# A change to a kernel

A Trainium2 kernel in Tile for eight cores. Each change is traced through the code before it is run; then its result is given, and at the end why.

## The inputs

From the reference program:

~~~python
D_MODEL = 1024
BATCH = 1
SEQ = 512
DEPTH = 1
DEC_BATCH = 1
DEC_SEQ = 512
PAST_LEN = 128
N_HEADS = 8
N_KV_HEADS = 2
Q_GROUP = N_HEADS // N_KV_HEADS
HEAD_DIM = 64
WINDOW = 128
ATTN_BLOCK = 128
ATTN_WIDTH = N_HEADS * HEAD_DIM
KV_WIDTH = N_KV_HEADS * HEAD_DIM
N_FOURIER_GROUPS = 8
FOURIER_GROUP_DIM = 64
FOURIER_WIDTH = N_FOURIER_GROUPS * FOURIER_GROUP_DIM
N_BRANCHES = 2
IN_WIDTH = FOURIER_WIDTH + ATTN_WIDTH + 2 * KV_WIDTH + N_BRANCHES * D_MODEL
PEER_HEADS = 8
PEER_NKEYS = 128
PEER_N_EXPERTS = PEER_NKEYS * PEER_NKEYS
PEER_TOPK = 16
PEER_KEY_DIM = 128
PEER_CHUNK = 128
PLE_DIM = 256
DEEPNORM_ALPHA = (2 * DEPTH) ** 0.25
DEEPNORM_BETA = (8 * DEPTH) ** -0.25
LN_EPS = 1e-5
NEG_INF = -1e30
kernel_name = 'hybrid_fnet_swa_peer_encoder'
_drawn_inputs = setup_float32
def setup_float32(seed: int = 0) -> dict:
    key = jax.random.key(0)
    ks = jax.random.split(key, 24)
    f32 = jnp.float32
    def nrm(k, shape, scale):
        return jax.random.normal(k, shape, f32) * scale
    return {
        'x_prompt': nrm(ks[0], (BATCH, SEQ, D_MODEL), 1.0),
        'x_sample': nrm(ks[1], (DEC_BATCH, DEC_SEQ, D_MODEL), 1.0),
        'p_prompt': nrm(ks[2], (DEPTH, BATCH, SEQ, PLE_DIM), 1.0),
        'p_sample': nrm(ks[3], (DEPTH, DEC_BATCH, DEC_SEQ, PLE_DIM), 1.0),
        'emb_ln_g': 1.0 + nrm(ks[4], (D_MODEL,), 0.02),
        'emb_ln_b': nrm(ks[5], (D_MODEL,), 0.02),
        'w_in': nrm(ks[6], (DEPTH, D_MODEL, IN_WIDTH), D_MODEL ** -0.5),
        'attn_sink': nrm(ks[7], (DEPTH, N_HEADS), 1.0),
        'w_fourier_out': nrm(ks[8], (DEPTH, FOURIER_WIDTH, D_MODEL), FOURIER_WIDTH ** -0.5),
        'w_attn_out': nrm(ks[9], (DEPTH, ATTN_WIDTH, D_MODEL), ATTN_WIDTH ** -0.5),
        'w_out': nrm(ks[10], (DEPTH, D_MODEL, D_MODEL), DEEPNORM_BETA * D_MODEL ** -0.5),
        'ln1_g': 1.0 + nrm(ks[11], (DEPTH, D_MODEL), 0.02),
        'ln1_b': nrm(ks[12], (DEPTH, D_MODEL), 0.02),
        'peer_w_q': nrm(ks[13], (DEPTH, D_MODEL, PEER_HEADS * 2 * PEER_KEY_DIM), D_MODEL ** -0.5),
        'peer_keys': nrm(ks[14], (DEPTH, PEER_HEADS, 2, PEER_NKEYS, PEER_KEY_DIM), PEER_KEY_DIM ** -0.5),
        'peer_u': nrm(ks[15], (DEPTH, PEER_N_EXPERTS, D_MODEL), D_MODEL ** -0.5),
        'peer_v': nrm(ks[16], (DEPTH, PEER_N_EXPERTS, D_MODEL), DEEPNORM_BETA),
        'ple_w_gate': nrm(ks[17], (DEPTH, D_MODEL, D_MODEL), D_MODEL ** -0.5),
        'ple_w_proj': nrm(ks[18], (DEPTH, PLE_DIM, D_MODEL), DEEPNORM_BETA * PLE_DIM ** -0.5),
        'ln2_g': 1.0 + nrm(ks[19], (DEPTH, D_MODEL), 0.02),
        'ln2_b': nrm(ks[20], (DEPTH, D_MODEL), 0.02),
    }
def setup_float32(seed=0):
    import zlib
    import numpy as np
    out = dict(_drawn_inputs(seed))
    spreads = {}
    factors = {'attn_sink': 6.114, 'ln2_g': 2.835, 'ln2_b': 2.949}
    for name, (base, spread) in spreads.items():
        noise = np.random.default_rng([zlib.crc32(name.encode()), seed]).standard_normal(out[name].shape)
        drawn = base * np.exp(spread * noise) if base else spread * noise
        out[name] = __import__('jax').numpy.asarray(drawn.astype(out[name].dtype))
    for name, factor in factors.items():
        out[name] = (out[name] * factor).astype(out[name].dtype)
    return out
def setup_inputs():
    return {k: jnp.asarray(v).astype(jnp.bfloat16) for k, v in setup_float32(0).items()}
~~~

## The kernel

This version passes the check below. Lines that stand in the diff are not repeated here, as marked.

~~~python
import numpy as np
import ml_dtypes
from concourse import mybir, bass
from concourse.kernels.custom_comms import mesh
BF = mybir.dt.bfloat16
F32 = mybir.dt.float32
I32 = mybir.dt.int32
AF = mybir.ActivationFunctionType
ALU = mybir.AluOpType
AX = mybir.AxisListType
RG = [list(range(8))]
ALPHA = 2 ** 0.25
# ... lines 13 to 18 stand in the diff
def _consts():
    bf = ml_dtypes.bfloat16
    S = 512
    n = np.arange(S)
    dft = np.zeros((4, 128, 4, 256), np.float64)
    csum = np.zeros((4, 128, 1), np.float32)
    dist = np.zeros((4, 128, 384), np.float64)
    for b in range(4):
        t = 128 * b + np.arange(128)
        for j in range(4):
            s = ((b + j) % 4) * 128 + np.arange(128)
            ang = 2 * np.pi * ((s[:, None] * t[None, :]) % S) / S
            dft[b, :, j, :128] = np.cos(ang) / np.sqrt(S)
            dft[b, :, j, 128:] = np.sin(ang) / np.sqrt(S)
        if b == 0:
            csum[b] = np.sqrt(S)
        rel = np.arange(128)[:, None] + 128 - np.arange(384)[None, :]
        kpos = (b - 1) * 128 + np.arange(384)[None, :]
        ok = (np.abs(rel) <= 128) & (kpos >= 0) & (kpos < S)
        dist[b] = np.where(ok, -np.abs(rel), -1e30)
    m = np.arange(64)
    ang = 2 * np.pi * np.outer(m, m) / 64
    cd = np.zeros((128, 128))
    sd = np.zeros((128, 128))
    for g in range(2):
        cd[g * 64:(g + 1) * 64, g * 64:(g + 1) * 64] = np.cos(ang) / 8
        sd[g * 64:(g + 1) * 64, g * 64:(g + 1) * 64] = -np.sin(ang) / 8
    eye = np.eye(128)
    slope = np.concatenate([eye * 2.0 ** -(h + 1) for h in range(NH)], axis=1)
# ... lines 48 to 63 stand in the diff
    with ExitStack() as st:
        pp = st.enter_context(tc.sbuf_pool(name="pp", bufs=1))
        psm = st.enter_context(tc.psum_pool(name="psm", bufs=6))
        pst = st.enter_context(tc.psum_pool(name="pst", bufs=2))
        def mm():
            return psm.tile([128, 512], F32, name="mm", tag="mm")
        def tr():
            return pst.tile([128, 1024], BF, name="tr", tag="tr")
        pack = pp.tile([128, 1536], BF, name="pack")
        ident = pack[:, 0:128]
        cdm = pack[:, 128:256]
# ... lines 75 to 81 stand in the diff
        g2 = pp.tile([128, 2, 1024], BF, name="g2")
        lnT = pp.tile([128, 32], F32, name="lnT")
        es = ExitStack()
        pa = es.enter_context(tc.sbuf_pool(name="pa", bufs=1))
        xs = [pa.tile([128, 1024], BF, name=f"xs{j}") for j in range(4)]
# ... lines 87 to 102 stand in the diff
            SC.dma_start(out=lnrow[8 * i:8 * i + 8, :], in_=ins[nme].rearrange("(k p) -> k p", p=128))
        for i, nme in enumerate(("ln1_g", "ln1_b")):
            SC.dma_start(out=lnrow[16 + 8 * i:24 + 8 * i, :], in_=ins[nme][0].rearrange("(k p) -> k p", p=128))
        w_in = ins["w_in"][0].rearrange("(k p) c -> p k c", p=128)
        slot1 = lambda nm: pp.tile([128, 16384], BF, name=nm, tag="slot1")
        slot2 = lambda nm: pp.tile([128, 10240], BF, name=nm, tag="slot2")
        slot3 = lambda nm: pp.tile([128, 16384], BF, name=nm, tag="slot3")
# ... lines 110 to 157 stand in the diff
        gT, bT, g1T, b1T = lnT[:, 0:8], lnT[:, 8:16], lnT[:, 16:24], lnT[:, 24:32]
        xT = {}
        for j in (0, 1, 3):
            pt = tr()
            for k in range(8):
                PE.transpose(pt[:, k * 128:(k + 1) * 128], xn[j][:, k * 128:(k + 1) * 128], ident)
            t = pa.tile([128, 8, 128], BF, name=f"xT{j}")
            for k in range(8):
                if k % 2:
                    V.tensor_scalar(out=t[:, k, :], in0=pt[:, k * 128:(k + 1) * 128], scalar1=gT[:, k:k + 1], scalar2=bT[:, k:k + 1], op0=ALU.mult, op1=ALU.add)
# ... lines 168 to 195 stand in the diff
            for k in range(8):
                PE.matmul(ps[:, c * 128:(c + 1) * 128], lhsT=wqkv[:, k, c * 128:(c + 1) * 128], rhs=xT[0][:, k, :], start=(k == 0), stop=(k == 7))
        SC.activation(out=qT[:].rearrange("p a b -> p (a b)"), in_=ps[:], func=AF.Copy, scale=0.125)
        kT = pa.tile([128, 2, 384], BF, name="kT")
        ps = mm()
        for s, j in enumerate((3, 0, 1)):
            for k in range(8):
                PE.matmul(ps[:, s * 128:(s + 1) * 128], lhsT=wqkv[:, k, 512:640], rhs=xT[j][:, k, :], start=(k == 0), stop=(k == 7))
        for kv in range(2):
            for hf in range(2):
                (V.tensor_copy if hf else SC.copy)(out=kT[hf * 64:hf * 64 + 64, kv, :], in_=ps[kv * 64:kv * 64 + 64, 0:384])
        vt = pa.tile([128, 3, 128], BF, name="vt")
        ps = mm()
        for s, j in enumerate((3, 0, 1)):
            for k in range(8):
                PE.matmul(ps[:, s * 128:(s + 1) * 128], lhsT=xT[j][:, k, :], rhs=wqkv[:, k, 640:768], start=(k == 0), stop=(k == 7))
        V.tensor_copy(vt[:].rearrange("p a b -> p (a b)"), ps[:, 0:384])
        psO = mm()
        rsum = pa.tile([128, 8], F32, name="rsum")
        negm = pa.tile([128, 8], F32, name="negm")
        mx = pa.tile([128, 8], F32, name="mx")
        for h in range(NH):
            c, half, kv = h // 2, h % 2, h // 4
            pr = slice(half * 64, half * 64 + 64)
            ps = mm()
            PE.matmul(ps[:, 0:384], lhsT=qT[pr, c, :], rhs=kT[pr, kv, :], start=True, stop=False)
            PE.matmul(ps[:, 0:384], lhsT=pack[:, 512 + h * 128:512 + (h + 1) * 128], rhs=dist[:], start=False, stop=True)
            V.tensor_reduce(out=mx[:, h:h + 1], in_=ps[:, 0:384], axis=AX.X, op=ALU.max)
            V.tensor_scalar(out=negm[:, h:h + 1], in0=mx[:, h:h + 1], scalar1=sink[:, h:h + 1], scalar2=-1.0, op0=ALU.max, op1=ALU.mult)
            pe_ = pa.tile([128, 384], BF, name=f"pexp{h % 2}")
            SC.activation(out=pe_[:], in_=ps[:, 0:384], func=AF.Exp, bias=negm[:, h:h + 1], accum_out=rsum[:, h:h + 1])
            pt = tr()
            for s in range(3):
                PE.transpose(pt[:, s * 128:(s + 1) * 128], pe_[:, s * 128:(s + 1) * 128], ident)
            pTt = pa.tile([128, 384], BF, name=f"pTt{h % 2}")
            nc.any.tensor_copy(pTt[:], pt[:, 0:384])
            for s in range(3):
                PE.matmul(psO[:, h * 64:(h + 1) * 64], lhsT=pTt[:, s * 128:(s + 1) * 128], rhs=vt[:, s, kv * 64:kv * 64 + 64], start=(s == 0), stop=(s == 2))
        es_ = pa.tile([128, 8], F32, name="es_")
        V.tensor_tensor(out=es_[:], in0=sink[:], in1=negm[:], op=ALU.add)
        SC.activation(out=es_[:], in_=es_[:], func=AF.Exp)
        V.tensor_tensor(out=es_[:], in0=es_[:], in1=rsum[:], op=ALU.add)
        V.reciprocal(es_[:], es_[:])
        ob = pa.tile([128, 8, 64], BF, name="ob")
        V.tensor_tensor(out=ob[:], in0=psO[:].rearrange("p (h d) -> p h d", h=8), in1=es_[:].unsqueeze(2).to_broadcast([128, 8, 64]), op=ALU.mult)
        pt = tr()
# ... lines 242 to 254 stand in the diff
            cs = slice(c * 512, (c + 1) * 512)
# ... lines 256 to 266 stand in the diff
        for k in range(8):
# ... lines 268 to 275 stand in the diff
            ps = mm()
            for k in range(8):
                PE.matmul(ps[:], lhsT=mgT[:, k, :], rhs=wout[:, k, cs], start=(k == 0), stop=(k == 7))
            V.scalar_tensor_tensor(out=y1[:, cs], in0=xr[:, cs], scalar=ALPHA, in1=ps[:], op0=ALU.mult, op1=ALU.add)
        rs1 = layer_stats(y1, "y1")
        xn1 = pa.tile([128, 1024], BF, name="xn1", tag="mg")
        V.tensor_scalar(out=xn1[:], in0=y1[:], scalar1=rs1[:, 0:1], scalar2=rs1[:, 1:2], op0=ALU.mult, op1=ALU.add)
        pt = tr()
        for k in range(8):
            PE.transpose(pt[:, k * 128:(k + 1) * 128], xn1[:, k * 128:(k + 1) * 128], ident)
        for k in range(8):
            if k % 2:
                V.tensor_scalar(out=x1T[:, k, :], in0=pt[:, k * 128:(k + 1) * 128], scalar1=g1T[:, k:k + 1], scalar2=b1T[:, k:k + 1], op0=ALU.mult, op1=ALU.add)
            else:
                SC.activation(out=x1T[:, k, :], in_=pt[:, k * 128:(k + 1) * 128], func=AF.Identity, scale=g1T[:, k:k + 1], bias=b1T[:, k:k + 1])
        mesh.tile_mesh_allgather_device(tc, xall[:], x1T[:], "R p k t -> S p R k t", replica_groups=RG)
        GP.tensor_tensor(out=base[:], in0=xn1[:], in1=gb[:, 2, :], op=ALU.mult)
        GP.tensor_tensor(out=base[:], in0=base[:], in1=gb[:, 3, :], op=ALU.add)
# ... lines 294 to 302 stand in the diff
            SY.dma_start(out=wq[:, :, c * 512:(c + 1) * 512], in_=pq[:, :, c * 512:(c + 1) * 512])
        kd = ins["peer_keys"][0].rearrange("h q n d -> n (h q) d")
        ply = slot2("ply")
        plg = ply[:, 0:8192].rearrange("p (k c) -> p k c", k=8)
        plp = ply[:, 8192:10240].rearrange("p (k c) -> p k c", k=2)
        keysT = pb.tile([128, 16, 128], BF, name="keysT")
        for c in range(2):
            pt = tr()
            kt = pb.tile([128, 1024], BF, name="kt", tag="unat", bufs=3)
            SY.dma_start(out=kt[:].rearrange("p (l d) -> p l d", l=8), in_=kd[:, c * 8:(c + 1) * 8, :])
# ... lines 313 to 331 stand in the diff
        qh = tk[:, 8192:10240].rearrange("p (a b) -> p a b", a=16)
        ql = tk[:, 10240:12288].rearrange("p (a b) -> p a b", a=16)
        msk = pb.tile([128, 2], I32, name="msk")
        V.memset(msk[:, 0:1], -128)
        V.memset(msk[:, 1:2], -16384)
        for c4 in range(4):
            ps = mm()
            for c in range(4):
                for k in range(8):
                    PE.matmul(ps[:, c * 128:(c + 1) * 128], lhsT=wq[:, k, (c4 * 4 + c) * 128:(c4 * 4 + c + 1) * 128], rhs=x1T[:, k, :], start=(k == 0), stop=(k == 7))
            SC.copy(out=qh[:, c4 * 4:(c4 + 1) * 4, :].rearrange("p a b -> p (a b)"), in_=ps[:])
            V.tensor_tensor(out=ql[:, c4 * 4:(c4 + 1) * 4, :].rearrange("p a b -> p (a b)"), in0=ps[:], in1=qh[:, c4 * 4:(c4 + 1) * 4, :].rearrange("p a b -> p (a b)"), op=ALU.subtract)
            ps2 = mm()
            for c in range(4):
                PE.matmul(ps2[:, c * 128:(c + 1) * 128], lhsT=qh[:, c4 * 4 + c, :], rhs=keysT[:, c4 * 4 + c, :], start=True, stop=False)
                PE.matmul(ps2[:, c * 128:(c + 1) * 128], lhsT=ql[:, c4 * 4 + c, :], rhs=keysT[:, c4 * 4 + c, :], start=False, stop=True)
            V.scalar_tensor_tensor(out=pk[:, c4 * 4:(c4 + 1) * 4, :].bitcast(I32), in0=ps2[:].rearrange("p (a b) -> p a b", a=4).bitcast(I32), scalar=msk[:, 0:1],
                                   in1=iotai[:].unsqueeze(1).to_broadcast([128, 4, 128]), op0=ALU.bitwise_and, op1=ALU.bitwise_or)
        tkv = lambda off, n, a: tk[:, off:off + 2 * n].bitcast(F32).rearrange("p (a b) -> p a b", a=a)
        t16 = pb.tile([128, 8, 2, 16], F32, name="t16")
        for l in range(16):
            h, p_ = l // 2, l % 2
            V.max(out=t16[:, h, p_, 0:8], in_=pk[:, l, :])
            V.match_replace(out=pk2[:, l, :], in_to_replace=t16[:, h, p_, 0:8], in_values=pk[:, l, :], imm_value=-3.0e38)
            V.max(out=t16[:, h, p_, 8:16], in_=pk2[:, l, :])
        i1s = pb.tile([128, 8, 16], I32, name="i1s")
        i2s = pb.tile([128, 8, 16], I32, name="i2s")
        V.tensor_scalar(out=i1s[:], in0=t16[:, :, 0, :].bitcast(I32), scalar1=127, scalar2=7, op0=ALU.bitwise_and, op1=ALU.logical_shift_left)
        V.tensor_scalar(out=i2s[:], in0=t16[:, :, 1, :].bitcast(I32), scalar1=127, scalar2=None, op0=ALU.bitwise_and)
        td = tkv(15488, 256, 16)
        tf = t16[:].rearrange("p h q k -> p (h q) k")
        V.tensor_tensor(out=td, in0=tf, in1=tf[:, :, 0:1].to_broadcast([128, 16, 16]), op=ALU.subtract)
        tdv = td.rearrange("p (h q) k -> p h q k", q=2)
        V.tensor_scalar(out=tdv[:, :, 1, :], in0=tdv[:, :, 1, :], scalar1=-SHIFT, scalar2=None, op0=ALU.add)
        cand = tkv(12288, 400, 8)
        cidx = tkv(13088, 400, 8).bitcast(I32)
        groups = []
        off = 0
        for a, nb in ((0, 16), (1, 8), (2, 5), (3, 4), (4, 3)):
            groups.append((off, slice(a, a + 1), slice(0, nb), nb))
            off += nb
        groups.append((off, slice(5, 16), slice(0, 1), 11))
        off += 11
        groups.append((off, slice(5, 8), slice(1, 2), 3))
        for off, sa, sb, n in groups:
            os_ = slice(off, off + n)
            V.tensor_tensor(out=cand[:, :, os_], in0=tdv[:, :, 0, sa].to_broadcast([128, 8, n]), in1=tdv[:, :, 1, sb].to_broadcast([128, 8, n]), op=ALU.add)
            V.tensor_tensor(out=cidx[:, :, os_], in0=i1s[:, :, sa].to_broadcast([128, 8, n]), in1=i2s[:, :, sb].to_broadcast([128, 8, n]), op=ALU.bitwise_or)
        fs = pb.tile([128, 8, 16], F32, name="fs")
        cand2 = tkv(13888, 400, 8)
        def top16(src):
            for h in range(8):
                V.max(out=fs[:, h, 0:8], in_=src[:, h, :])
                V.match_replace(out=cand2[:, h, :], in_to_replace=fs[:, h, 0:8], in_values=src[:, h, :], imm_value=-3.0e38)
                V.max(out=fs[:, h, 8:16], in_=cand2[:, h, :])
        top16(cand)
        drop = tkv(14688, 400, 8)
        V.tensor_tensor(out=drop, in0=cand, in1=fs[:, :, 15:16].to_broadcast([128, 8, 50]), op=ALU.is_lt)
        V.scalar_tensor_tensor(out=cand.bitcast(I32), in0=cand.bitcast(I32), scalar=msk[:, 1:2], in1=cidx, op0=ALU.bitwise_and, op1=ALU.bitwise_or)
        V.scalar_tensor_tensor(out=cand, in0=drop, scalar=-1.0e30, in1=cand, op0=ALU.mult, op1=ALU.add)
        top16(cand)
        ge = pb.tile([128, 8, 16], F32, name="ge")
        SC.activation(out=ge[:], in_=fs[:], func=AF.Exp, bias=SHIFT)
        gs_ = pb.tile([128, 8], F32, name="gs_")
        V.tensor_reduce(out=gs_[:], in_=ge[:], axis=AX.X, op=ALU.add)
        V.reciprocal(gs_[:], gs_[:])
        rt = pb.tile([128, 3, 128], BF, name="rt")
        V.tensor_tensor(out=rt[:, 0, :].rearrange("p (h k) -> p h k", h=8), in0=ge[:], in1=gs_[:].unsqueeze(2).to_broadcast([128, 8, 16]), op=ALU.mult)
        ei = pb.tile([128, 2, 128], I32, name="ei")
        fsi = fs[:].rearrange("p h k -> p (h k)").bitcast(I32)
        V.tensor_scalar(out=ei[:, 0, :], in0=fsi, scalar1=16383, scalar2=7, op0=ALU.bitwise_and, op1=ALU.logical_shift_right)
        V.tensor_scalar(out=ei[:, 1, :], in0=fsi, scalar1=127, scalar2=None, op0=ALU.bitwise_and)
        V.tensor_copy(rt[:, 1:3, :], ei[:])
# ... lines 405 to 473 stand in the diff
~~~

## The check

Each version is built for the chip and then run in the instruction-level simulator with its race detector on. The run must end, and the outputs must be finite and agree with the reference within bounds. A version can fail by a data race, a semaphore race, a deadlock, NaN or inf, wrong values, a read of memory that it has not written, or a refusal by the build. The simulator fills memory that was never written with NaN and refuses most reads of bytes that still belong to an earlier tile. Tile gives a tile its slot at its first write; tiles of one tag take their slots in the order in which the code first writes them, while other ready work may be reordered; a deadlock over slots is found when the kernel is built.

## Change 1, to the kernel above

~~~diff
--- before.py
+++ after.py
@@ -13,6 +13,7 @@
 EPS = 1e-5
 NH = 8
 SHIFT = 2.0 ** -6
+TB = 16
 def input_shard_spec():
     ax = ("core_a", "core_b", "hbm")
     return {"peer_u": (None, ax, None), "peer_v": (None, ax, None)}
@@ -48,16 +49,20 @@
     iota = np.broadcast_to(np.arange(128)[None, :], (128, 128))
     pack = np.concatenate([eye, cd, sd, iota, slope], axis=1)
     return (dft.reshape(4, 128, 1024).astype(bf), csum, dist.astype(bf), pack.astype(bf),
-            np.ascontiguousarray(iota).astype(np.int32))
+            np.ascontiguousarray(iota).astype(np.int32),
+            np.broadcast_to(np.eye(8)[:, None, :], (8, 128, 8)).astype(np.float32).copy(),
+            np.broadcast_to(np.arange(128)[None, :, None], (128, 128, TB)).reshape(128, 128 * TB).astype(bf))
 def kernel(tc, ins, outs):
     nc = tc.nc
     V, SC, PE, GP, SY = nc.vector, nc.scalar, nc.tensor, nc.gpsimd, nc.sync
-    dft_np, csum_np, dist_np, pack_np, iota_np = _consts()
+    dft_np, csum_np, dist_np, pack_np, iota_np, sel_np, iotax_np = _consts()
     dft_d = nc.inline_tensor(dft_np, name="dft_c")
     csum_d = nc.inline_tensor(csum_np, name="csum_c")
     dist_d = nc.inline_tensor(dist_np, name="dist_c")
     pack_d = nc.inline_tensor(pack_np, name="pack_c")
     iota_d = nc.inline_tensor(iota_np, name="iota_c")
+    sel_d = nc.inline_tensor(sel_np, name="sel_c")
+    iotax_d = nc.inline_tensor(iotax_np, name="iotax_c")
     pid = nc.sync.partition_id()
     blk = nc.sync.snap(pid % 4)
     from contextlib import ExitStack
@@ -75,7 +80,6 @@
         sdm = pack[:, 256:384]
         iotab = pack[:, 384:512]
         iotai = pp.tile([128, 128], I32, name="iotai")
-        uT = pp.tile([128, 16, 8, 128], BF, name="uT")
         xall = pp.tile([128, 8, 8, 128], BF, name="xall")
         base = pp.tile([128, 1024], F32, name="base")
         x1T = pp.tile([128, 8, 128], BF, name="x1T")
@@ -87,16 +91,14 @@
         pT = pp.tile([128, 2, 128], BF, name="pT")
         pin = pa.tile([128, 256], BF, name="pin")
         with tc.If(pid < 4) as cmp:
-            for j in range(4):
+            for j in (0, 1, 3, 2):
                 SY.dma_start(out=xs[j][:], in_=ins["x_prompt"][0, bass.ds(((blk + j) % 4) * 128, 128), :])
             SY.dma_start(out=pin[:], in_=ins["p_prompt"][0, 0, bass.ds(blk * 128, 128), :])
         with cmp.Else():
-            for j in range(4):
+            for j in (0, 1, 3, 2):
                 SY.dma_start(out=xs[j][:], in_=ins["x_sample"][0, bass.ds(((blk + j) % 4) * 128, 128), :])
             SY.dma_start(out=pin[:], in_=ins["p_sample"][0, 0, bass.ds(blk * 128, 128), :])
         SC.dma_start(out=pack[:], in_=pack_d[:, :])
-        dft = pa.tile([128, 4, 256], BF, name="dft")
-        SY.dma_start(out=dft[:].rearrange("p a b -> p (a b)"), in_=dft_d[bass.ds(blk, 1), :, :].rearrange("o p c -> p (o c)"))
         gb = pa.tile([128, 4, 1024], BF, name="gb")
         lnrow = pa.tile([32, 128], BF, name="lnrow")
         for i, nme in enumerate(("emb_ln_g", "emb_ln_b")):
@@ -110,48 +112,53 @@
         w2 = slot2("w2")
         wf = w2[:, 0:4096].rearrange("p (k c) -> p k c", k=8)
         wqkv = w2[:, 4096:10240].rearrange("p (k c) -> p k c", k=8)
-        SY.dma_start(out=wf, in_=w_in[:, :, 0:512])
         SY.dma_start(out=wqkv, in_=w_in[:, :, 512:1280])
         dist = pa.tile([128, 384], BF, name="dist")
         SY.dma_start(out=dist[:], in_=dist_d[bass.ds(blk, 1), :, :].rearrange("o p c -> p (o c)"))
         csum = pa.tile([128, 1], F32, name="csum")
         SY.dma_start(out=csum[:], in_=csum_d[bass.ds(blk, 1), :, :].rearrange("o p c -> p (o c)"))
+        dft = pa.tile([128, 4, 256], BF, name="dft")
+        SY.dma_start(out=dft[:].rearrange("p a b -> p (a b)"), in_=dft_d[bass.ds(blk, 1), :, :].rearrange("o p c -> p (o c)"))
+        SY.dma_start(out=wf, in_=w_in[:, :, 0:512])
         w1 = slot1("wg")
         wg = w1[:].rearrange("p (k c) -> p k c", k=8)
-        SY.dma_start(out=wg, in_=w_in[:, :, 1280:3328])
+        for c in range(4):
+            SY.dma_start(out=wg[:, :, c * 512:(c + 1) * 512], in_=w_in[:, :, 1280 + c * 512:1792 + c * 512])
         w3 = slot3("w3")
         wfo = w3[:, 0:4096].rearrange("p (k c) -> p k c", k=4)
         wao = w3[:, 4096:8192].rearrange("p (k c) -> p k c", k=4)
         wout = w3[:, 8192:16384].rearrange("p (k c) -> p k c", k=8)
         sink = pa.tile([128, 8], BF, name="sink")
         SC.dma_start(out=sink[:], in_=ins["attn_sink"][0:1, :].to_broadcast([128, 8]))
-        for i, nme in enumerate(("emb_ln_g", "emb_ln_b")):
-            SC.dma_start(out=gb[:, i, :], in_=ins[nme][:].unsqueeze(0).to_broadcast([128, 1024]))
         SY.dma_start(out=wfo, in_=ins["w_fourier_out"][0].rearrange("(k p) c -> p k c", p=128))
         SY.dma_start(out=wao, in_=ins["w_attn_out"][0].rearrange("(k p) c -> p k c", p=128))
         SY.dma_start(out=wout, in_=ins["w_out"][0].rearrange("(k p) c -> p k c", p=128))
+        for i, nme in enumerate(("emb_ln_g", "emb_ln_b")):
+            SY.dma_start(out=gb[:, i, :], in_=ins[nme][:].unsqueeze(0).to_broadcast([128, 1024]))
+        sel = pp.tile([128, 8], F32, name="sel")
+        SY.dma_start(out=sel[:], in_=sel_d[bass.ds(pid, 1), :, :].rearrange("o p c -> p (o c)"))
         for i, nme in enumerate(("ln1_g", "ln1_b", "ln2_g", "ln2_b")):
             SY.dma_start(out=(gb[:, 2 + i, :] if i < 2 else g2[:, i - 2, :]), in_=ins[nme][0:1, :].to_broadcast([128, 1024]))
         SC.dma_start(out=iotai[:], in_=iota_d[:, :])
         mhalf = pp.tile([128, 1], F32, name="mhalf")
         V.memset(mhalf[:], -0.5)
-        def layer_stats(x, tagp):
-            s6 = pp.tile([128, 2, 6], F32, name="s6" + tagp)
+        def layer_stats(x, tagp, m=128):
+            s6 = pp.tile([m, 2, 6], F32, name="s6" + tagp)
             for h in range(2):
                 V.bn_stats(out=s6[:, h, :], in_=x[:, h * 512:(h + 1) * 512])
-            mv = pp.tile([128, 2], F32, name="mv" + tagp)
+            mv = pp.tile([m, 2], F32, name="mv" + tagp)
             V.bn_aggr(out=mv[:], in_=s6[:].rearrange("p a b -> p (a b)"))
-            rs = pp.tile([128, 2], F32, name="rs" + tagp)
+            rs = pp.tile([m, 2], F32, name="rs" + tagp)
             V.tensor_scalar(out=mv[:, 1:2], in0=mv[:, 1:2], scalar1=EPS, scalar2=None, op0=ALU.add)
-            GP.tensor_tensor(out=rs[:, 0:1], in0=mv[:, 1:2], in1=mhalf[:], op=ALU.pow)
+            GP.tensor_tensor(out=rs[:, 0:1], in0=mv[:, 1:2], in1=mhalf[0:m, :], op=ALU.pow)
             V.scalar_tensor_tensor(out=rs[:, 1:2], in0=mv[:, 0:1], scalar=-1.0, in1=rs[:, 0:1], op0=ALU.mult, op1=ALU.mult)
             return rs
-        xn = []
-        for j in range(4):
+        xn = {}
+        for j in (0, 1, 3, 2):
             rs = layer_stats(xs[j], f"x{j}")
             t = pa.tile([128, 1024], BF, name=f"xn{j}")
             V.tensor_scalar(out=t[:], in0=xs[j][:], scalar1=rs[:, 0:1], scalar2=rs[:, 1:2], op0=ALU.mult, op1=ALU.add)
-            xn.append(t)
+            xn[j] = t
         pt = tr()
         PE.transpose(pt[:, 0:32], lnrow[:], ident[0:32, 0:32])
         V.tensor_copy(lnT[:], pt[:, 0:32])
@@ -168,28 +175,6 @@
                 else:
                     SC.activation(out=t[:, k, :], in_=pt[:, k * 128:(k + 1) * 128], func=AF.Identity, scale=gT[:, k:k + 1], bias=bT[:, k:k + 1])
             xT[j] = t
-        yT = pa.tile([128, 8, 256], BF, name="yT")
-        for k in range(8):
-            ps = mm()
-            for j in range(4):
-                PE.matmul(ps[:, 0:256], lhsT=xn[j][:, k * 128:(k + 1) * 128], rhs=dft[:, j, :], start=(j == 0), stop=(j == 3))
-            if k % 2:
-                V.tensor_scalar(out=yT[:, k, :], in0=ps[:, 0:256], scalar1=gT[:, k:k + 1], scalar2=None, op0=ALU.mult)
-            else:
-                SC.activation(out=yT[:, k, :], in_=ps[:, 0:256], func=AF.Copy, scale=gT[:, k:k + 1])
-        V.scalar_tensor_tensor(out=yT[:, :, 0], in0=bT, scalar=csum[:, 0:1], in1=yT[:, :, 0], op0=ALU.mult, op1=ALU.add)
-        zT = pa.tile([128, 4, 256], BF, name="zT")
-        for c in range(4):
-            ps = mm()
-            for k in range(8):
-                PE.matmul(ps[:, 0:256], lhsT=wf[:, k, c * 128:(c + 1) * 128], rhs=yT[:, k, :], start=(k == 0), stop=(k == 7))
-            V.tensor_copy(zT[:, c, :], ps[:, 0:256])
-        fT = pa.tile([128, 4, 128], BF, name="fT")
-        ps = mm()
-        for c in range(4):
-            PE.matmul(ps[:, c * 128:(c + 1) * 128], lhsT=cdm, rhs=zT[:, c, 0:128], start=True, stop=False)
-            PE.matmul(ps[:, c * 128:(c + 1) * 128], lhsT=sdm, rhs=zT[:, c, 128:256], start=False, stop=True)
-        V.tensor_copy(fT[:].rearrange("p a b -> p (a b)"), ps[:])
         qT = pa.tile([128, 4, 128], BF, name="qT")
         ps = mm()
         for c in range(4):
@@ -242,13 +227,35 @@
         oT = pa.tile([128, 4, 128], BF, name="oT")
         for c in range(4):
             PE.transpose(pt[:, c * 128:(c + 1) * 128], ob[:].rearrange("p h d -> p (h d)")[:, c * 128:(c + 1) * 128], ident)
-        V.tensor_copy(oT[:].rearrange("p a b -> p (a b)"), pt[:, 0:512])
-        sg = pa.tile([128, 2048], BF, name="sg")
+        V.tensor_scalar(out=oT[:].rearrange("p a b -> p (a b)"), in0=pt[:, 0:512], scalar1=0.5, scalar2=None, op0=ALU.mult)
+        yT = pa.tile([128, 8, 256], BF, name="yT")
+        for k in range(8):
+            ps = mm()
+            for j in range(4):
+                PE.matmul(ps[:, 0:256], lhsT=xn[j][:, k * 128:(k + 1) * 128], rhs=dft[:, j, :], start=(j == 0), stop=(j == 3))
+            if k % 2:
+                V.tensor_scalar(out=yT[:, k, :], in0=ps[:, 0:256], scalar1=gT[:, k:k + 1], scalar2=None, op0=ALU.mult)
+            else:
+                SC.activation(out=yT[:, k, :], in_=ps[:, 0:256], func=AF.Copy, scale=gT[:, k:k + 1])
+        V.scalar_tensor_tensor(out=yT[:, :, 0], in0=bT, scalar=csum[:, 0:1], in1=yT[:, :, 0], op0=ALU.mult, op1=ALU.add)
+        zT = pa.tile([128, 4, 256], BF, name="zT")
+        for c in range(4):
+            ps = mm()
+            for k in range(8):
+                PE.matmul(ps[:, 0:256], lhsT=wf[:, k, c * 128:(c + 1) * 128], rhs=yT[:, k, :], start=(k == 0), stop=(k == 7))
+            V.tensor_copy(zT[:, c, :], ps[:, 0:256])
+        fT = pa.tile([128, 4, 128], BF, name="fT")
+        ps = mm()
+        for c in range(4):
+            PE.matmul(ps[:, c * 128:(c + 1) * 128], lhsT=cdm, rhs=zT[:, c, 0:128], start=True, stop=False)
+            PE.matmul(ps[:, c * 128:(c + 1) * 128], lhsT=sdm, rhs=zT[:, c, 128:256], start=False, stop=True)
+        V.tensor_scalar(out=fT[:].rearrange("p a b -> p (a b)"), in0=ps[:], scalar1=0.5, scalar2=None, op0=ALU.mult)
+        sg = pa.tile([128, 2048], F32, name="sg")
         for c in range(4):
             ps = mm()
             for k in range(8):
                 PE.matmul(ps[:], lhsT=xT[0][:, k, :], rhs=wg[:, k, c * 512:(c + 1) * 512], start=(k == 0), stop=(k == 7))
-            SC.activation(out=sg[:, c * 512:(c + 1) * 512], in_=ps[:], func=AF.Sigmoid)
+            SC.activation(out=sg[:, c * 512:(c + 1) * 512], in_=ps[:], func=AF.Tanh, scale=0.5)
         mg = pa.tile([128, 1024], BF, name="mg")
         mt = pa.tile([128, 2, 512], BF, name="mt")
         for c in range(2):
@@ -256,11 +263,11 @@
             psf = mm()
             for k in range(4):
                 PE.matmul(psf[:], lhsT=fT[:, k, :], rhs=wfo[:, k, cs], start=(k == 0), stop=(k == 3))
-            V.tensor_tensor(out=mt[:, c, :], in0=psf[:], in1=sg[:, cs], op=ALU.mult)
+            V.scalar_tensor_tensor(out=mt[:, c, :], in0=sg[:, cs], scalar=1.0, in1=psf[:], op0=ALU.add, op1=ALU.mult)
             psa = mm()
             for k in range(4):
                 PE.matmul(psa[:], lhsT=oT[:, k, :], rhs=wao[:, k, cs], start=(k == 0), stop=(k == 3))
-            V.tensor_tensor(out=mg[:, cs], in0=psa[:], in1=sg[:, 1024 + c * 512:1536 + c * 512], op=ALU.mult)
+            V.scalar_tensor_tensor(out=mg[:, cs], in0=sg[:, 1024 + c * 512:1536 + c * 512], scalar=1.0, in1=psa[:], op0=ALU.add, op1=ALU.mult)
             V.tensor_tensor(out=mg[:, cs], in0=mg[:, cs], in1=mt[:, c, :], op=ALU.add)
         pt = tr()
         mgT = pa.tile([128, 8, 128], BF, name="mgT", tag="xT1")
@@ -268,8 +275,8 @@
             PE.transpose(pt[:, k * 128:(k + 1) * 128], mg[:, k * 128:(k + 1) * 128], ident)
         V.tensor_copy(mgT[:].rearrange("p a b -> p (a b)"), pt[:])
         xr = pa.tile([128, 1024], F32, name="xr")
-        GP.tensor_tensor(out=xr[:], in0=xn[0][:], in1=gb[:, 0, :], op=ALU.mult)
-        GP.tensor_tensor(out=xr[:], in0=xr[:], in1=gb[:, 1, :], op=ALU.add)
+        V.tensor_tensor(out=xr[:], in0=xn[0][:], in1=gb[:, 0, :], op=ALU.mult)
+        V.tensor_tensor(out=xr[:], in0=xr[:], in1=gb[:, 1, :], op=ALU.add)
         y1 = xr
         for c in range(2):
             cs = slice(c * 512, (c + 1) * 512)
@@ -294,9 +301,9 @@
         pt = tr()
         for k in range(2):
             PE.transpose(pt[:, k * 128:(k + 1) * 128], pin[:, k * 128:(k + 1) * 128], ident)
-        V.tensor_copy(pT[:].rearrange("p a b -> p (a b)"), pt[:, 0:256])
+        V.tensor_scalar(out=pT[:].rearrange("p a b -> p (a b)"), in0=pt[:, 0:256], scalar1=0.5, scalar2=None, op0=ALU.mult)
         es.close()
-        pb = st.enter_context(tc.sbuf_pool(name="pb", bufs=1))
+        pb = st.enter_context(tc.sbuf_pool(name="pb", bufs=1, reuse_waits="tile"))
         wq = slot1("wq")[:].rearrange("p (k c) -> p k c", k=8)
         pq = ins["peer_w_q"][0].rearrange("(k p) c -> p k c", p=128)
         for c in range(4):
@@ -313,19 +320,6 @@
             for k in range(8):
                 PE.transpose(pt[:, k * 128:(k + 1) * 128], kt[:, k * 128:(k + 1) * 128], ident)
             V.tensor_copy(keysT[:, c * 8:(c + 1) * 8, :].rearrange("p a b -> p (a b)"), pt[:])
-        un = ins["peer_u"][0].rearrange("(l p) d -> l p d", p=128)
-        for l in range(16):
-            ut = pb.tile([128, 1024], BF, name="unat", bufs=3)
-            SY.dma_start(out=ut[:], in_=un[l])
-            pt = tr()
-            for k in range(8):
-                PE.transpose(pt[:, k * 128:(k + 1) * 128], ut[:, k * 128:(k + 1) * 128], ident)
-            if l % 2:
-                V.tensor_copy(uT[:, l, :, :].rearrange("p a b -> p (a b)"), pt[:])
-            else:
-                SC.copy(out=uT[:, l, :, :].rearrange("p a b -> p (a b)"), in_=pt[:])
-        SY.dma_start(out=plg, in_=ins["ple_w_gate"][0].rearrange("(k p) c -> p k c", p=128))
-        SY.dma_start(out=plp, in_=ins["ple_w_proj"][0].rearrange("(k p) c -> p k c", p=128))
         tk = slot3("tk")
         pk = tk[:, 0:4096].bitcast(F32).rearrange("p (a b) -> p a b", a=16)
         pk2 = tk[:, 4096:8192].bitcast(F32).rearrange("p (a b) -> p a b", a=16)
@@ -405,69 +399,98 @@
         pt = tr()
         for k in range(3):
             PE.transpose(pt[:, k * 128:(k + 1) * 128], rt[:, k, :], ident)
-        rT = pb.tile([128, 3, 128], F32, name="rT")
+        rT = pb.tile([128, 3, 128], BF, name="rT")
         V.tensor_copy(rT[:].rearrange("p a b -> p (a b)"), pt[:, 0:384])
+        def DENSE():
+            un = ins["peer_u"][0].rearrange("(l p) d -> l p d", p=128)
+            for l in range(16):
+                ut = pb.tile([128, 1024], BF, name="unat", bufs=3)
+                SY.dma_start(out=ut[:], in_=un[l])
+                pt = tr()
+                for k in range(8):
+                    PE.transpose(pt[:, k * 128:(k + 1) * 128], ut[:, k * 128:(k + 1) * 128], ident)
+                uT = pp.tile([128, 8, 128], BF, name="uT", tag="uT", bufs=7)
+                SC.copy(out=uT[:].rearrange("p a b -> p (a b)"), in_=pt[:])
+                for hh in range(2):
+                    ps = mm()
+                    for k in range(8):
+                        PE.matmul(ps[:], lhsT=uT[:, k, :], rhs=xall[:, hh * 4:(hh + 1) * 4, k, :], start=(k == 0), stop=(k == 7))
+                    SC.activation(out=Ab[:, l, hh * 4:(hh + 1) * 4, :].rearrange("p a b -> p (a b)"), in_=ps[:], func=AF.Gelu)
         Ab = pb.tile([128, 16, 8, 128], BF, name="Ab")
-        for l in range(16):
-            for hh in range(2):
-                ps = mm()
-                for k in range(8):
-                    PE.matmul(ps[:], lhsT=uT[:, l, k, :], rhs=xall[:, hh * 4:(hh + 1) * 4, k, :], start=(k == 0), stop=(k == 7))
-                SC.activation(out=Ab[:, l, hh * 4:(hh + 1) * 4, :].rearrange("p a b -> p (a b)"), in_=ps[:], func=AF.Gelu)
+        SY.dma_start(out=plg, in_=ins["ple_w_gate"][0].rearrange("(k p) c -> p k c", p=128))
+        SY.dma_start(out=plp, in_=ins["ple_w_proj"][0].rearrange("(k p) c -> p k c", p=128))
+        iotax = pb.tile([128, 128, TB], BF, name="iotax")
+        SY.dma_start(out=iotax[:].rearrange("p a b -> p (a b)"), in_=iotax_d[:, :])
+        NQ = 4
+        TQ = 128 // NQ
+        gx = slot3("gx")
+        Grx = [slot2("Grx"), pb.tile([128, 8192], BF, name="Gry")]
+        Grs = []
+        n = 0
+        for q in range(NQ):
+            Gr = Grx[q // 2][:, (q % 2) * 4096:(q % 2 + 1) * 4096].rearrange("p (s f) -> p s f", s=8)
+            Gs = gx[:, (q % 2) * 4096:(q % 2 + 1) * 4096].rearrange("p (s l t) -> p s l t", s=8, l=16)
+            for tb in range(TQ // TB):
+                o = 8192 + (n % 2) * 4096
+                n += 1
+                oh1 = gx[:, o:o + 2048].rearrange("p (i t) -> p i t", t=TB)
+                oh2 = gx[:, o + 2048:o + 4096].rearrange("p (i t) -> p i t", t=TB)
+                ts = slice(q * TQ + tb * TB, q * TQ + (tb + 1) * TB)
+                bc = lambda j: rT[:, j, ts].unsqueeze(1).to_broadcast([128, 128, TB])
+                V.tensor_tensor(out=oh1, in0=iotax[:], in1=bc(1), op=ALU.is_equal)
+                V.tensor_tensor(out=oh1, in0=oh1, in1=bc(0), op=ALU.mult)
+                V.tensor_tensor(out=oh2, in0=iotax[:], in1=bc(2), op=ALU.is_equal)
+                for t4 in range(TB // 4):
+                    ps = mm()
+                    for i in range(4):
+                        PE.matmul(ps[:, i * 128:(i + 1) * 128], lhsT=oh2[:, :, t4 * 4 + i], rhs=oh1[:, :, t4 * 4 + i], start=True, stop=True)
+                    tq = tb * TB + t4 * 4
+                    SC.copy(out=Gs[:, :, :, tq:tq + 4].rearrange("p s l t -> p t (s l)"), in_=ps[:].rearrange("p (t e) -> p t e", t=4))
+            mesh.tile_mesh_alltoall_device(tc, Gr, Gs.rearrange("p s l t -> p s (l t)"), replica_groups=RG)
+            Grs.append(Gr)
+        DENSE()
+        for r in range(8):
+            for q in range(NQ):
+                gv = Grs[q][:, r, :].rearrange("p (l t) -> p l t", l=16)
+                av = Ab[:, :, r, q * TQ:(q + 1) * TQ]
+                V.tensor_tensor(out=av, in0=av, in1=gv, op=ALU.mult)
         for c in range(2):
             pg = pb.tile([128, 512], F32, name="pg")
             cs = slice(c * 512, (c + 1) * 512)
             ps = mm()
             for k in range(8):
                 PE.matmul(ps[:], lhsT=x1T[:, k, :], rhs=plg[:, k, cs], start=(k == 0), stop=(k == 7))
-            SC.activation(out=pg[:], in_=ps[:], func=AF.Sigmoid)
+            SC.activation(out=pg[:], in_=ps[:], func=AF.Tanh, scale=0.5)
             ps = mm()
             for k in range(2):
                 PE.matmul(ps[:], lhsT=pT[:, k, :], rhs=plp[:, k, cs], start=(k == 0), stop=(k == 1))
-            V.tensor_tensor(out=pg[:], in0=ps[:], in1=pg[:], op=ALU.mult)
+            V.scalar_tensor_tensor(out=pg[:], in0=pg[:], scalar=1.0, in1=ps[:], op0=ALU.add, op1=ALU.mult)
             V.scalar_tensor_tensor(out=base[:, cs], in0=base[:, cs], scalar=ALPHA, in1=pg[:], op0=ALU.mult, op1=ALU.add)
-        NQ = 4
-        TQ = 128 // NQ
-        Gs = slot3("Gs")[:].rearrange("p (h s l t) -> p h s l t", h=NQ, s=8, l=16)
-        Grx = slot2("Grx")
-        for q in range(NQ):
-            Gr = Grx[:, (q % 2) * 4096:(q % 2 + 1) * 4096].rearrange("p (s f) -> p s f", s=8)
-            for tq in range(TQ // 4):
-                ps = mm()
-                for i in range(4):
-                    t = q * TQ + tq * 4 + i
-                    oh1 = pb.tile([128, 128], BF, name="oh1", bufs=6)
-                    oh2 = pb.tile([128, 128], BF, name="oh2", bufs=6)
-                    V.tensor_scalar(out=oh1[:], in0=iotab, scalar1=rT[:, 1, t:t + 1], scalar2=rT[:, 0, t:t + 1], op0=ALU.is_equal, op1=ALU.mult)
-                    V.tensor_scalar(out=oh2[:], in0=iotab, scalar1=rT[:, 2, t:t + 1], scalar2=None, op0=ALU.is_equal)
-                    PE.matmul(ps[:, i * 128:(i + 1) * 128], lhsT=oh2[:], rhs=oh1[:], start=True, stop=True)
-                SC.copy(out=Gs[:, q, :, :, tq * 4:tq * 4 + 4].rearrange("p s l t -> p t (s l)"), in_=ps[:].rearrange("p (t e) -> p t e", t=4))
-            mesh.tile_mesh_alltoall_device(tc, Gr, Gs[:, q].rearrange("p s l t -> p s (l t)"), replica_groups=RG)
-            for r in range(8):
-                gv = Gr[:, r, :].rearrange("p (l t) -> p l t", l=16)
-                V.tensor_tensor(out=Ab[:, :, r, q * TQ:(q + 1) * TQ], in0=Ab[:, :, r, q * TQ:(q + 1) * TQ], in1=gv, op=ALU.mult)
         vsb = slot1("vsb")[:].rearrange("p (l d) -> p l d", l=16)
         SY.dma_start(out=vsb, in_=ins["peer_v"][0].rearrange("(l p) d -> p l d", p=128))
         fin = slot3("fin")
-        for dh in range(2):
-            Os = fin[:, dh * 4096:(dh + 1) * 4096].rearrange("p (s d) -> p s d", s=8)
-            for r in range(8):
-                ps = mm()
+        o0, n = 0, 0
+        for grp in ([0, 1, 2], [3, 4, 5], [6], [7]):
+            ng = len(grp)
+            Os = fin[:, 3072 * (n % 2):3072 * (n % 2) + 1024 * ng].rearrange("p (c d) -> p c d", c=ng)
+            for c, r in enumerate(grp):
+                p0, p1 = mm(), mm()
                 for l in range(16):
-                    PE.matmul(ps[:], lhsT=Ab[:, l, r, :], rhs=vsb[:, l, dh * 512:(dh + 1) * 512], start=(l == 0), stop=(l == 15))
-                if r % 2:
-                    V.tensor_copy(Os[:, r, :], ps[:])
-                else:
-                    SC.copy(out=Os[:, r, :], in_=ps[:])
-            c_ = pb.tile([128, 512], BF, name=f"cm{dh}")
-            mesh.tile_mesh_reducescatter_device(tc, c_[:], Os, "R p S d -> S p d", replica_groups=RG)
-            V.tensor_tensor(out=base[:, dh * 512:(dh + 1) * 512], in0=base[:, dh * 512:(dh + 1) * 512], in1=c_[:], op=ALU.add)
-        rs2 = layer_stats(base, "y2")
-        yb = pb.tile([128, 1024], BF, name="yb", tag="unat", bufs=3)
-        V.tensor_scalar(out=yb[:], in0=base[:], scalar1=rs2[:, 0:1], scalar2=rs2[:, 1:2], op0=ALU.mult, op1=ALU.add)
-        V.tensor_tensor(out=yb[:], in0=yb[:], in1=g2[:, 0, :], op=ALU.mult)
-        V.tensor_tensor(out=yb[:], in0=yb[:], in1=g2[:, 1, :], op=ALU.add)
-        yall = fin[:, 8192:16384].rearrange("p (r d) -> p r d", r=8)
-        mesh.tile_mesh_allgather_device(tc, yall, yb[:], "R p d -> S p R d", replica_groups=RG)
-        for s in range(2):
-            (SY if s else SC).dma_start(out=outs[s][0].rearrange("(r p) d -> p r d", p=128), in_=yall[:, s * 4:(s + 1) * 4, :])
+                    for dh, ps in enumerate((p0, p1)):
+                        PE.matmul(ps[:], lhsT=Ab[:, l, r, :], rhs=vsb[:, l, dh * 512:(dh + 1) * 512], start=(l == 0), stop=(l == 15))
+                for dh, ps in enumerate((p0, p1)):
+                    V.scalar_tensor_tensor(out=Os[:, c, dh * 512:(dh + 1) * 512], in0=base[:, dh * 512:(dh + 1) * 512], scalar=sel[:, r:r + 1], in1=ps[:], op0=ALU.mult, op1=ALU.add)
+            yr = pb.tile([16 * ng, 1024], BF, name="yr", tag="yr", bufs=2)
+            mesh.tile_mesh_reducescatter_device(tc, yr[:], Os, "R (S p) c d -> S (c p) d", replica_groups=RG)
+            m = 16 * ng
+            rs2 = layer_stats(yr[:], f"o{n}", m)
+            yb = pb.tile([m, 1024], BF, name="yb", tag="yb", bufs=2)
+            V.tensor_scalar(out=yb[:], in0=yr[:], scalar1=rs2[:, 0:1], scalar2=rs2[:, 1:2], op0=ALU.mult, op1=ALU.add)
+            V.tensor_tensor(out=yb[:], in0=yb[:], in1=g2[0:m, 0, :], op=ALU.mult)
+            V.tensor_tensor(out=yb[:], in0=yb[:], in1=g2[0:m, 1, :], op=ALU.add)
+            ya = fin[:, 6144 + 1024 * o0:6144 + 1024 * (o0 + ng)].rearrange("p (c d) -> p c d", c=ng)
+            mesh.tile_mesh_allgather_device(tc, ya, yb[:], "R (c p) d -> S (R p) c d", sizes=dict(c=ng), replica_groups=RG)
+            for c, r in enumerate(grp):
+                SY.dma_start(out=outs[r // 4][0, (r % 4) * 128:(r % 4 + 1) * 128, :], in_=ya[:, c, :])
+            o0 += ng
+            n += 1
~~~

### Trace

1. The hunks in order.
 - Constants: `TB = 16`, `sel_np` (8,128,8), `iotax_np` (128,2048).
 - `pp` loses the 32 KiB `uT`. Loads are reordered; `wg` comes in four pieces; `sel` is added; `layer_stats` takes `m`; `xn` becomes a dict.
 - The Fourier block moves behind attention.
 - Sigmoid becomes Tanh with 0.5 factors on `oT`, `fT`, `pT`. `xr` moves from GpSimd to Vector.
 - `pb` gets `reuse_waits="tile"`. The `uT` build moves into `DENSE()` with tag `uT`, 7 buffers.
 - `rT` becomes BF. One-hots live in `gx` (slot3), receive buffers in `Grx` (slot2) and `Gry`, all four exchanges come first, then `DENSE()`, the products, and only then the gate block that reads `plg` and `plp`.
 - The tail works in groups of 3, 3, 1 and 1 with tags `yr` and `yb`.

2. Moved loads. `dft` is written by its DMA after `csum` and read only in the moved `yT` matmuls. `wf` and `wqkv` are disjoint columns of `w2`, 0..4095 and 4096..10239. The `wg` pieces start at 1280, 1792, 2304 and 2816 and end at 3328, as before. The dict `xn` is filled for 0, 1, 3, 2, and `xT` reads 0, 1, 3. Every moved read has its writer ahead of it.

3. Tanh algebra: sigmoid(z) = 0.5(1 + tanh(z/2)). `scale=0.5` supplies z/2, `scalar=1.0 ... op0=ALU.add, op1=ALU.mult` gives (tanh+1)·product, and the missing 0.5 sits on `fT`, `oT` and `pT`. Each instruction has one PSUM tensor input (`psf`, `psa` or `ps`), and the other tensor is in SBUF. The values stand.

4. Is `rT` in BF precise enough? It holds gate weights that were already BF in `rt`, and indices up to 127, which bf16 holds exactly. `iotax` entry (p, i, t) is i, and `oh1` is [128, i, t] against `rT[:, j, ts]` broadcast over i, so the comparison matches expert by token. Nothing is lost.

5. Space. In `pp`: pack 3072, iotai 512, xall 16384, base 4096, x1T 2048, g2 4096, lnT 128, pT 512, slots 32768+20480+32768, uT 7×2048=14336, giving 131200. `sel`, `mhalf` and nine sets of statistics, rounded up to 32 B each, add about 1216.
 In `pb`: keysT 4096, unat 6144, msk 32, t16 1024, i1s and i2s 1024, fs and ge 1024, gs_ 32, rt 768, ei 1024, rT 768, Ab 32768, iotax 4096, Gry 16384, pg 2048, yr 4096, yb 4096, giving 79424.
 Together 211840. The Trainium skill's SBUF page puts the usable part near 208 KiB, about 212,800 B, so about 1,000 B remain. It is tight, but the printed tiles fit.

6. Slot3 order: `w3`, `tk`, `gx`, `fin`. Readers of `tk` end with the second `top16(cand)`, whose results lie in `fs` in `pb`. `gx` is first written by the first one-hot afterwards. Readers of `gx` end with the fourth exchange; `fin` is first written in the tail, whose matmuls read `Ab` after the products. This chain runs forward only.

7. Slot2 order: `w2`, `ply`, `Grx`, with one buffer (`pp` has `bufs=1`). `ply` is first written by `SY.dma_start(out=plg, ...)`, just after `Ab` is declared. `Grx` is first written by `mesh.tile_mesh_alltoall_device(tc, Gr, ...)` at q=0, since `Grx[0]` is `slot2("Grx")`. In the old code the gate block stood between these, so `ply` was finished. Now `lhsT=x1T[:, k, :], rhs=plg[:, k, cs]` and `rhs=plp[:, k, cs]` come after all exchanges, `DENSE()` and the products. Can those matmuls still run early enough to release `ply`?

8. Their data allow it: `x1T`, `plg`, `plp` and `pT` do not depend on `Grx`. Their PSUM tiles do not: they come from `mm()`, tag `mm`, 6 buffers, and tiles of one tag are first written in code order. Counting from the first one-hot tile: each q has TQ/TB = 2 blocks of 4 tiles, so 8 tiles. q=0 takes 0..7, q=1 8..15, q=2 16..23, q=3 24..31. `DENSE()` takes 16×2 = 32, 32..63. The gate's first tile is number 64, so tile 58 and all earlier ones must be released before it has a buffer.

9. Releasing tiles 16..23 takes `SC.copy(out=Gs[:, :, :, tq:tq + 4]...)` at q=2. `Gs` uses `gx[:, (q % 2) * 4096:...]`: columns 0..4095 at q=0, 4096..8191 at q=1, and 0..4095 again at q=2. So the q=2 copies must follow the q=0 exchange, which reads those bytes. Tiles 0..15 drain, as q=1 uses the other half; tile 16 does not.

10. The loop closes:
 - the q=0 exchange writes `Grx` and needs the slot of `ply`;
 - `ply` is released after its last accessor, the `plp` matmul of the gate block;
 - that matmul needs an `mm` buffer numbered past 58;
 - those need tile 16 to be drained by the q=2 copy;
 - that copy waits for the q=0 exchange to have read `Gs`.
 Does a larger pool or second slot open it? `bufs=6` is far less than the 48 tiles between 16 and 64, and `slot2` has one buffer. `Gry` serves only q=2 and q=3. Could the exchange read `Gs` before its destination is free? The body of the mesh call is not printed; as written, it is one transfer from `Gs` to `Gr`, and this is the one doubt.

11. The remaining places. `uT` with 7 buffers is filled by `SC.copy` and read by two rounds of matmuls, forward only. The one-hot halves alternate at 8192 and 12288, so o+4096 ends at 16384. In the tail `Os` is at most 3072 + 3072 = 6144, where `ya` begins, and `ya` ends at 6144 + 8192 = 14336, inside 16384. `sel[:, r:r + 1]` adds `base` once, on the core's own block. For ng=3, 16·3 = 48 rows suit `g2[0:m]` and `mhalf[0:m]`. `(p0, p1)` are two accumulation groups in two `mm` tiles of one bank each, so neither start clears the other.

12. Weighing: values, ranges and printed space hold. The one fault found is the circular wait between the slot of `ply` and the PSUM tiles queued in front of its readers. It follows from tag order on every schedule, and would be met as slots are given out when the kernel is built, before any simulated read. The forecast is a deadlock, with the unseen staging inside the exchange as the main reservation.

Verdict before the run: it deadlocks (chance of passing: 9 in 100).

### Result

The version deadlocked.

~~~text
concourse.bass_interp.DeadlockException: Deadlock detected!
Tile Grx_1118 (needed by I-1175, InstRemoteDMABroadcastHostgenTriggerAnt from custom_comms/mesh.py::135) is waiting for a slot of tag 'slot2' of pool 'pp' (bufs=1); all of that tag's slots are held by ply_764.
Tile tr_1659 (needed by I-1660, InstMatmult from kernel.py::411) is waiting for a slot of tag 'tr' (without tag= or offset=, a tile's tag is its name) of pool 'pst' (bufs=2); all of that tag's slots are held by tr_1593, tr_1626.
Tile uT_1602 (needed by I-1603, InstTensorCopy from kernel.py::413) is waiting for a slot of tag 'uT' (without tag= or offset=, a tile's tag is its name) of pool 'pp' (bufs=7); all of that tag's slots are held by uT_1371, uT_1404, uT_1437, uT_1470, uT_1503, uT_1536, uT_1569.
Tile unat_1756 (needed by I-1757, InstDMACopy from kernel.py::408) is waiting for a slot of tag 'unat' (without tag= or offset=, a tile's tag is its name) of pool 'pb' (bufs=3); all of that tag's slots are held by unat_1657, unat_1690, unat_1723.
Tile mm_1282 (needed by I-1283, InstMatmult from kernel.py::446) is waiting for a slot of tag 'mm' (without tag= or offset=, a tile's tag is its name) of pool 'psm' (bufs=6); all of that tag's slots are held by mm_1243, mm_1249, mm_1255, mm_1261, mm_1270, mm_1276.
If the tiles on a line above must be live at the same time, raise bufs= for their tag or give some of them another tag.
Core 0, ins I-1178, InstRemoteDMABroadcastHostgenTriggerAnt from custom_comms/mesh.py::144 deadlocked waiting for instruction I-1175, InstRemoteDMABroadcastHostgenTriggerAnt from custom_comms/mesh.py::135 to complete in instruction I-1178
Core 0, ins I-1179, InstRemoteWaitInc from custom_comms/mesh.py::156 deadlocked waiting for instruction I-1178, InstRemoteDMABroadcastHostgenTriggerAnt from custom_comms/mesh.py::144 to complete in instruction I-1179
[cut]
~~~

## Trying a fix

Steps 7 to 10 found this. `Grx_1118` at I-1175 waits for `slot2`, held by `ply_764`; `mm_1282` waits behind the six tiles from `mm_1243` to `mm_1276`, and the `uT`, `tr` and `unat` lines are `DENSE()` queued behind. The gate block must precede the first exchange.

~~~diff
--- before.py
+++ after.py
@@ -422,4 +422,16 @@
         iotax = pb.tile([128, 128, TB], BF, name="iotax")
         SY.dma_start(out=iotax[:].rearrange("p a b -> p (a b)"), in_=iotax_d[:, :])
+        for c in range(2):
+            pg = pb.tile([128, 512], F32, name="pg")
+            cs = slice(c * 512, (c + 1) * 512)
+            ps = mm()
+            for k in range(8):
+                PE.matmul(ps[:], lhsT=x1T[:, k, :], rhs=plg[:, k, cs], start=(k == 0), stop=(k == 7))
+            SC.activation(out=pg[:], in_=ps[:], func=AF.Tanh, scale=0.5)
+            ps = mm()
+            for k in range(2):
+                PE.matmul(ps[:], lhsT=pT[:, k, :], rhs=plp[:, k, cs], start=(k == 0), stop=(k == 1))
+            V.scalar_tensor_tensor(out=pg[:], in0=pg[:], scalar=1.0, in1=ps[:], op0=ALU.add, op1=ALU.mult)
+            V.scalar_tensor_tensor(out=base[:, cs], in0=base[:, cs], scalar=ALPHA, in1=pg[:], op0=ALU.mult, op1=ALU.add)
         NQ = 4
         TQ = 128 // NQ
@@ -455,16 +467,4 @@
                 av = Ab[:, :, r, q * TQ:(q + 1) * TQ]
                 V.tensor_tensor(out=av, in0=av, in1=gv, op=ALU.mult)
-        for c in range(2):
-            pg = pb.tile([128, 512], F32, name="pg")
-            cs = slice(c * 512, (c + 1) * 512)
-            ps = mm()
-            for k in range(8):
-                PE.matmul(ps[:], lhsT=x1T[:, k, :], rhs=plg[:, k, cs], start=(k == 0), stop=(k == 7))
-            SC.activation(out=pg[:], in_=ps[:], func=AF.Tanh, scale=0.5)
-            ps = mm()
-            for k in range(2):
-                PE.matmul(ps[:], lhsT=pT[:, k, :], rhs=plp[:, k, cs], start=(k == 0), stop=(k == 1))
-            V.scalar_tensor_tensor(out=pg[:], in0=pg[:], scalar=1.0, in1=ps[:], op0=ALU.add, op1=ALU.mult)
-            V.scalar_tensor_tensor(out=base[:, cs], in0=base[:, cs], scalar=ALPHA, in1=pg[:], op0=ALU.mult, op1=ALU.add)
         vsb = slot1("vsb")[:].rearrange("p (l d) -> p l d", l=16)
         SY.dma_start(out=vsb, in_=ins["peer_v"][0].rearrange("(l p) d -> p l d", p=128))
~~~

The gate's four `mm` tiles now precede the 32 one-hot tiles, so the last `plp` matmul depends on nothing in `Grx` and `ply` is released before the q=0 exchange. Its inputs `x1T`, `pT`, `base`, `plg` and `plp` are all written above it. No tile is added, so the space total stays at 211840. What remains is a fault the deadlock hid, most likely in the collectives of the new tail or in the reuse of `Os` between its groups. Chance of passing: 77 in 100.

The patched version passed the check.

The pass confirms that the moved gate block ends the deadlock, and no tail fault showed; the patched version was not run on a chip. The patch cures the fault for the check and gives up only the gate block's place after the products. "The gate block must precede the first exchange" claims too much: it is enough that its `mm` tiles come before those of q=2, or that `ply` has another slot.

## Why change 1 failed

The deciding rule, from the check's statement, is that tiles of one tag are first written in code order: the `plp` matmul that frees `ply` cannot get its `mm` tile before the q=2 tiles, which cannot drain without the q=0 exchange. Before the change, the gate block stood ahead of `Grx = slot2("Grx")`, so its `mm` tiles came before all one-hot tiles and `ply` could be released first.

On a chip. The build stops while the instructions are being ordered, so no program exists and nothing reaches a chip.

The trace in hindsight. The forecast was right. Step 7 found the shared slot; steps 8 to 10 decided it by closing the circle through the `mm` order and the `Gs` half.

Step 10 says of the exchange "as written, it is one transfer from `Gs` to `Gr`", which the message does not settle: it prints two trigger instructions, the second waiting for the first, and does not say what each moves. That sentence was a guess about an unprinted body. Its open doubt, whether the exchange could read `Gs` before its destination is free, is settled as far as the first trigger goes: it needs the `Grx` tile.

Step 8's last sentence, that "tile 58 and all earlier ones must be released", claims more than is shown: with six buffers, tile 64 needs at least 59 of tiles 0 to 63 released, whichever they are. The circle closes all the same, because none of the eight q=2 tiles can drain and they alone outnumber the six buffers.

To carry over. When a block that reads a tile of a one-buffer tag is moved later, check whether the next tile of that tag is needed before the block's own tiles, in PSUM or SBUF, can get buffers in code order.
